# Down projection of the FFN rewritten to produce tokens on partitions, with the closing transposes and the output stores reworked to match

A Trainium2 kernel in raw Bass, reviewed for correctness before it was run.

## The reference

~~~python
import math
import jax, jax.numpy as jnp
from jax import lax
import numpy as np
D_MODEL = 1024
BATCH = 1
SEQ = 512
DEPTH = 1
HEAD_DIM = 64
NSA_HEADS = 8
NSA_GROUPS = 2
NSA_HPG = NSA_HEADS // NSA_GROUPS
CMP_LEN = 32
CMP_STRIDE = 16
CMP_HIDDEN = 2 * HEAD_DIM
SLC_BLOCK = 64
SLC_TOPN = 8
WINDOW = 256
FORCE_BONUS = 1.0e4
DIFF_HEADS = 4
FOX_HEADS = 8
N_BRANCH = 3
BRANCH_WIDTH = 512
D_FF = 2816
CONV_W = 3
Q_BLOCK = 128
EPS = 1e-6
NEG = -1.0e30
NSA_Q = NSA_HEADS * HEAD_DIM
NSA_KV = 3 * 2 * NSA_GROUPS * HEAD_DIM
NSA_GATE = 3 * NSA_HEADS
DIFF_Q = DIFF_HEADS * 2 * HEAD_DIM
DIFF_K = DIFF_HEADS * 2 * HEAD_DIM
DIFF_V = DIFF_HEADS * 2 * HEAD_DIM
FOX_Q = FOX_HEADS * HEAD_DIM
FOX_K = FOX_HEADS * HEAD_DIM
FOX_V = FOX_HEADS * HEAD_DIM
FOX_F = FOX_HEADS
MERGE_G = N_BRANCH * D_MODEL
IN_SIZES = (NSA_Q, NSA_KV, NSA_GATE, DIFF_Q, DIFF_K, DIFF_V, FOX_Q, FOX_K, FOX_V, FOX_F, MERGE_G)
D_IN = NSA_Q + NSA_KV + NSA_GATE + DIFF_Q + DIFF_K + DIFF_V + FOX_Q + FOX_K + FOX_V + FOX_F + MERGE_G
kernel_name = "hybrid_nsa_diff_fox_convffn"
def rms_norm(x, g):
    xf = x.astype(jnp.float32)
    y = xf * lax.rsqrt(jnp.mean(xf * xf, axis=-1, keepdims=True) + EPS)
    return (y * g.astype(jnp.float32)).astype(x.dtype)
def alibi_slopes(n):
    return jnp.asarray(2.0 ** (-8.0 * np.arange(1, n + 1) / n), jnp.float32)
def masked_softmax(logits, mask):
    p = jax.nn.softmax(jnp.where(mask, logits, NEG), axis=-1)
    return jnp.where(mask, p, 0.0)
def unblock(y):
    y = jnp.moveaxis(y, 0, 1)
    return y.reshape((y.shape[0], y.shape[1] * y.shape[2]) + y.shape[3:])
def compress(raw, pe, w1, w2, idx):
    B = raw.shape[0]
    G, hd = raw.shape[2], raw.shape[3]
    nc, L = idx.shape
    blocks = raw[:, idx] + pe[:, None, :]
    flat = jnp.transpose(blocks, (0, 1, 3, 2, 4)).reshape(B, nc, G, L * hd)
    return jax.nn.gelu(flat @ w1) @ w2
def nsa_attention(q, k_cmp, v_cmp, k_slc, v_slc, k_win, v_win, gate_logits, cmp_end):
    B, S, H, hd = q.shape
    G, R = NSA_GROUPS, NSA_HPG
    nc = k_cmp.shape[1]
    ns = S // SLC_BLOCK
    n_sel = min(SLC_TOPN, ns)
    slopes = alibi_slopes(H).reshape(G, R)
    c_start = jnp.arange(nc) * CMP_STRIDE
    s_start = jnp.arange(ns) * SLC_BLOCK
    overlap = ((c_start[:, None] < s_start[None, :] + SLC_BLOCK)
               & (c_start[:, None] + CMP_LEN > s_start[None, :])).astype(jnp.float32)
    kb = jnp.transpose(k_slc.reshape(B, ns, SLC_BLOCK, G, hd), (0, 3, 1, 2, 4))
    vb = jnp.transpose(v_slc.reshape(B, ns, SLC_BLOCK, G, hd), (0, 3, 1, 2, 4))
    pad = ((0, 0), (WINDOW, 0), (0, 0), (0, 0))
    kw_pad = jnp.pad(k_win, pad)
    vw_pad = jnp.pad(v_win, pad)
    gather = jax.vmap(jax.vmap(lambda blocks, ix: blocks[ix]))
    blk_ids = jnp.arange(ns)
    sl = slopes[None, :, :, None]
    def chunk(c):
        t0 = c * Q_BLOCK
        tpos = t0 + jnp.arange(Q_BLOCK)
        qg = lax.dynamic_slice_in_dim(q, t0, Q_BLOCK, axis=1).reshape(B, Q_BLOCK, G, R, hd)
        dist_c = tpos[:, None] - cmp_end[None, :]
        s_c = jnp.einsum('btgrd,bngd->bgrtn', qg, k_cmp).astype(jnp.float32)
        s_c = s_c - sl[..., None] * dist_c.astype(jnp.float32)
        p_c = masked_softmax(s_c, dist_c >= 0)
        o_c = jnp.einsum('bgrtn,bngd->btgrd', p_c.astype(v_cmp.dtype), v_cmp)
        imp = jnp.einsum('bgrtn,nj->bgtj', p_c, overlap)
        cur = tpos // SLC_BLOCK
        causal_blk = blk_ids[None, :] <= cur[:, None]
        forced = ((blk_ids[None, :] == 0) | (blk_ids[None, :] == cur[:, None])
                  | (blk_ids[None, :] == cur[:, None] - 1))
        score = jnp.where(causal_blk, jnp.where(forced, imp + FORCE_BONUS, imp), NEG)
        sel = lax.top_k(score, n_sel)[1]
        ks = gather(kb, sel)
        vs = gather(vb, sel)
        spos = sel[..., None] * SLC_BLOCK + jnp.arange(SLC_BLOCK)
        dist_s = (tpos[None, None, :, None, None] - spos)[:, :, None]
        s_s = jnp.einsum('btgrd,bgtnkd->bgrtnk', qg, ks).astype(jnp.float32)
        s_s = s_s - sl[..., None, None] * dist_s.astype(jnp.float32)
        m = n_sel * SLC_BLOCK
        p_s = masked_softmax(s_s.reshape(B, G, R, Q_BLOCK, m),
                             (dist_s >= 0).reshape(B, G, 1, Q_BLOCK, m))
        o_s = jnp.einsum('bgrtm,bgtmd->btgrd', p_s.astype(vs.dtype),
                         vs.reshape(B, G, Q_BLOCK, m, hd))
        kw = lax.dynamic_slice_in_dim(kw_pad, t0, Q_BLOCK + WINDOW, axis=1)
        vw = lax.dynamic_slice_in_dim(vw_pad, t0, Q_BLOCK + WINDOW, axis=1)
        wpos = t0 - WINDOW + jnp.arange(Q_BLOCK + WINDOW)
        dist_w = tpos[:, None] - wpos[None, :]
        mask_w = (wpos[None, :] >= 0) & (dist_w >= 0) & (dist_w < WINDOW)
        s_w = jnp.einsum('btgrd,bsgd->bgrts', qg, kw).astype(jnp.float32)
        s_w = s_w - sl[..., None] * dist_w.astype(jnp.float32)
        p_w = masked_softmax(s_w, mask_w)
        o_w = jnp.einsum('bgrts,bsgd->btgrd', p_w.astype(vw.dtype), vw)
        gc = jax.nn.sigmoid(lax.dynamic_slice_in_dim(gate_logits, t0, Q_BLOCK, axis=1)
                            .reshape(B, Q_BLOCK, 3, G, R, 1))
        o = gc[:, :, 0] * o_c + gc[:, :, 1] * o_s + gc[:, :, 2] * o_w
        return o.reshape(B, Q_BLOCK, H * hd)
    return unblock(lax.map(chunk, jnp.arange(S // Q_BLOCK)))
def diff_attention(q, k, v, lam):
    B, S, H = q.shape[0], q.shape[1], q.shape[2]
    slopes = alibi_slopes(H)[None, :, None, None, None]
    kpos = jnp.arange(S)
    def chunk(c):
        t0 = c * Q_BLOCK
        tpos = t0 + jnp.arange(Q_BLOCK)
        qc = lax.dynamic_slice_in_dim(q, t0, Q_BLOCK, axis=1)
        dist = tpos[:, None] - kpos[None, :]
        s = jnp.einsum('bthcd,bshcd->bhcts', qc, k).astype(jnp.float32)
        s = s - slopes * dist.astype(jnp.float32)
        p = masked_softmax(s, dist >= 0)
        a = p[:, :, 0] - lam * p[:, :, 1]
        return jnp.einsum('bhts,bshe->bthe', a.astype(v.dtype), v)
    return unblock(lax.map(chunk, jnp.arange(S // Q_BLOCK)))
def forgetting_attention(q, k, v, log_f):
    S = q.shape[1]
    F = jnp.transpose(jnp.cumsum(log_f, axis=1), (0, 2, 1))
    kpos = jnp.arange(S)
    def chunk(c):
        t0 = c * Q_BLOCK
        tpos = t0 + jnp.arange(Q_BLOCK)
        qc = lax.dynamic_slice_in_dim(q, t0, Q_BLOCK, axis=1)
        Fc = lax.dynamic_slice_in_dim(F, t0, Q_BLOCK, axis=2)
        s = jnp.einsum('bthd,bshd->bhts', qc, k).astype(jnp.float32)
        s = s + Fc[..., :, None] - F[..., None, :]
        p = masked_softmax(s, tpos[:, None] >= kpos[None, :])
        return jnp.einsum('bhts,bshd->bthd', p.astype(v.dtype), v)
    return unblock(lax.map(chunk, jnp.arange(S // Q_BLOCK)))
def conv_ffn(h, w_up, conv_w, conv_b, w_down):
    S = h.shape[1]
    u, g = jnp.split(h @ w_up, 2, axis=-1)
    up = jnp.pad(u, ((0, 0), (CONV_W - 1, 0), (0, 0)))
    uc = conv_b
    for j in range(CONV_W):
        uc = uc + conv_w[j] * up[:, j:j + S]
    return (jax.nn.gelu(uc) * g) @ w_down
def setup_inputs(seed: int = 0) -> dict:
    key = jax.random.key(seed)
    ks = jax.random.split(key, 24)
    f32 = jnp.float32
    n = lambda k, shape, scale: (jax.random.normal(k, shape, f32) * scale)
    gain = lambda k, shape: 1.0 + 0.02 * jax.random.normal(k, shape, f32)
    L, hd = CMP_LEN, HEAD_DIM
    return {
        "x": jax.random.normal(ks[0], (BATCH, SEQ, D_MODEL), f32),
        "attn_norm_g": gain(ks[1], (DEPTH, D_MODEL)),
        "w_in": n(ks[2], (DEPTH, D_MODEL, D_IN), D_MODEL ** -0.5),
        "nsa_q_g": gain(ks[3], (DEPTH, hd)),
        "nsa_k_g": gain(ks[4], (DEPTH, 3, hd)),
        "cmp_pe": n(ks[5], (DEPTH, 2, L, hd), 0.02),
        "cmp_w1": n(ks[6], (DEPTH, 2, L * hd, CMP_HIDDEN), (L * hd) ** -0.5),
        "cmp_w2": n(ks[7], (DEPTH, 2, CMP_HIDDEN, hd), CMP_HIDDEN ** -0.5),
        "diff_q_g": gain(ks[8], (DEPTH, hd)),
        "diff_k_g": gain(ks[9], (DEPTH, hd)),
        "diff_lam": n(ks[10], (DEPTH, 4, hd), 0.1),
        "diff_subln_g": gain(ks[11], (DEPTH, 2 * hd)),
        "fox_q_g": gain(ks[12], (DEPTH, hd)),
        "fox_k_g": gain(ks[13], (DEPTH, hd)),
        "fox_b": jax.random.uniform(ks[14], (DEPTH, FOX_HEADS), f32, 1.0, 4.0),
        "w_br": n(ks[15], (DEPTH, N_BRANCH, BRANCH_WIDTH, D_MODEL), BRANCH_WIDTH ** -0.5),
        "w_o": n(ks[16], (DEPTH, D_MODEL, D_MODEL), D_MODEL ** -0.5),
        "ffn_norm_g": gain(ks[17], (DEPTH, D_MODEL)),
        "w_up": n(ks[18], (DEPTH, D_MODEL, 2 * D_FF), D_MODEL ** -0.5),
        "conv_w": n(ks[19], (DEPTH, CONV_W, D_FF), CONV_W ** -0.5),
        "conv_b": n(ks[20], (DEPTH, D_FF), 0.02),
        "w_down": n(ks[21], (DEPTH, D_FF, D_MODEL), D_FF ** -0.5),
    }
def reference(x, attn_norm_g, w_in, nsa_q_g, nsa_k_g, cmp_pe, cmp_w1, cmp_w2,
              diff_q_g, diff_k_g, diff_lam, diff_subln_g, fox_q_g, fox_k_g, fox_b,
              w_br, w_o, ffn_norm_g, w_up, conv_w, conv_b, w_down):
    B, S, D = x.shape
    hd = HEAD_DIM
    scale = hd ** -0.5
    split_points = [int(v) for v in np.cumsum(IN_SIZES)[:-1]]
    nc = (S - CMP_LEN) // CMP_STRIDE + 1
    cmp_idx = jnp.arange(nc)[:, None] * CMP_STRIDE + jnp.arange(CMP_LEN)[None, :]
    cmp_end = cmp_idx[:, -1]
    h = x
    for l in range(DEPTH):
        a = rms_norm(h, attn_norm_g[l])
        (nq, nkv, ngate, dq, dk, dv, fq, fk, fv, ff, mg) = jnp.split(a @ w_in[l], split_points, axis=-1)
        qa = rms_norm(nq.reshape(B, S, NSA_HEADS, hd), nsa_q_g[l]) * scale
        kv = nkv.reshape(B, S, 3, 2, NSA_GROUPS, hd)
        k_cmp = rms_norm(compress(kv[:, :, 0, 0], cmp_pe[l, 0], cmp_w1[l, 0], cmp_w2[l, 0], cmp_idx),
                         nsa_k_g[l, 0])
        v_cmp = compress(kv[:, :, 0, 1], cmp_pe[l, 1], cmp_w1[l, 1], cmp_w2[l, 1], cmp_idx)
        k_slc = rms_norm(kv[:, :, 1, 0], nsa_k_g[l, 1])
        k_win = rms_norm(kv[:, :, 2, 0], nsa_k_g[l, 2])
        o_a = nsa_attention(qa, k_cmp, v_cmp, k_slc, kv[:, :, 1, 1], k_win, kv[:, :, 2, 1],
                            ngate.reshape(B, S, 3, NSA_HEADS), cmp_end)
        lam_init = 0.8 - 0.6 * math.exp(-0.3 * l)
        lv = diff_lam[l].astype(jnp.float32)
        lam = jnp.exp(jnp.sum(lv[0] * lv[1])) - jnp.exp(jnp.sum(lv[2] * lv[3])) + lam_init
        qb = rms_norm(dq.reshape(B, S, DIFF_HEADS, 2, hd), diff_q_g[l]) * scale
        kb = rms_norm(dk.reshape(B, S, DIFF_HEADS, 2, hd), diff_k_g[l])
        ob = diff_attention(qb, kb, dv.reshape(B, S, DIFF_HEADS, 2 * hd), lam)
        o_b = (rms_norm(ob, diff_subln_g[l]) * (1.0 - lam_init)).reshape(B, S, BRANCH_WIDTH)
        qc = rms_norm(fq.reshape(B, S, FOX_HEADS, hd), fox_q_g[l]) * scale
        kc = rms_norm(fk.reshape(B, S, FOX_HEADS, hd), fox_k_g[l])
        log_f = jax.nn.log_sigmoid((ff + fox_b[l]).astype(jnp.float32))
        o_c = forgetting_attention(qc, kc, fv.reshape(B, S, FOX_HEADS, hd), log_f).reshape(B, S, BRANCH_WIDTH)
        gates = jax.nn.sigmoid(mg.reshape(B, S, N_BRANCH, D))
        merged = (gates[:, :, 0] * (o_a @ w_br[l, 0]) + gates[:, :, 1] * (o_b @ w_br[l, 1])
                  + gates[:, :, 2] * (o_c @ w_br[l, 2]))
        h = h + merged @ w_o[l]
        h = h + conv_ffn(rms_norm(h, ffn_norm_g[l]), w_up[l], conv_w[l], conv_b[l], w_down[l])
    return h
_drawn_inputs = setup_inputs
def setup_inputs(seed=0):
    import zlib
    import numpy as np
    out = dict(_drawn_inputs(seed))
    spreads = {}
    factors = {'attn_norm_g': 3.057,
     'nsa_q_g': 8.0,
     'nsa_k_g': 8.0,
     'cmp_pe': 8.0,
     'diff_q_g': 7.556,
     'diff_k_g': 6.541,
     'diff_subln_g': 6.041,
     'fox_q_g': 8.0,
     'fox_k_g': 8.0,
     'ffn_norm_g': 3.997,
     'conv_b': 5.638}
    for name, (base, spread) in spreads.items():
        noise = np.random.default_rng([zlib.crc32(name.encode()), seed]).standard_normal(out[name].shape)
        drawn = base * np.exp(spread * noise) if base else spread * noise
        out[name] = __import__('jax').numpy.asarray(drawn.astype(out[name].dtype))
    for name, factor in factors.items():
        out[name] = (out[name] * factor).astype(out[name].dtype)
    return out
~~~

## The kernel before

This version passed the check below.

Parts that the change does not touch are left out, as marked.

~~~python
import concourse.bass as bass
from concourse import mybir
from contextlib import ExitStack
P = 128
S = 512
D = 1024
HD = 64
TT = S // P
KD = D // P
D_FF = 2816
NF = D_FF // P
NCMP = 31
EPS = 1e-6
LAM_INIT = 0.2
BLOCK = 2048
RING = 3
C_ATTN, C_FFN = 0, 8
C_CONVW = 16
C_CONVB = C_CONVW + 3 * NF
C_SUBLN = C_CONVB + NF
C_QG = C_SUBLN + 1
C_KG = C_QG + 3
C_PE = C_KG + 5
C_LAM = C_PE + 32
C_FOXB = C_LAM + 4 * HD
C_END = C_FOXB + 8
K_ID, K_D, K_W, K_M, K_DC, K_SEL, K_VALID, K_U = 0, 128, 640, 1152, 1280, 1408, 2432, 2433
K_END = 3329
NSA, DIFF, FOX = 0, 1, 2
PROJ = {NSA: ["cmp", "small", "nq0", "nq1", "slc", "win"],
        DIFF: ["dq0", "dq1", "dk0", "dk1", "dv0", "dv1"],
        FOX: ["fq0", "fq1", "fk0", "fk1", "fv0", "fv1"]}
BLOCKS = [(NSA, PROJ[NSA][0])]
# ... lines 34 to 38 left out
BI = {n: i for i, n in enumerate(BLOCKS)}
B_UP = len(BLOCKS)
N_UP = D_FF // 256
B_DOWN = B_UP + 2 * N_UP
N_DOWN = NF // 2
N_BLOCKS = B_DOWN + N_DOWN
assert B_UP % 2 == 0
LN_EXP = "natural_log_exp_and_others"
# ... lines 47 to 57 left out
GATE_STEPS = KD * 3
FILL = KD * GATE_STEPS
HEAD_FILL = {NSA: 24, DIFF: 4, FOX: 4}
# ... lines 61 to 64 left out
def attention_events(m):
    U = len(units_of(m))
# ... lines 67 to 125 left out
def build(nc, x, wblk, w1, w2, params, consts, out):
    f32, f32r = mybir.dt.float32, mybir.dt.float32r
    ACT, ALU, AX = mybir.ActivationFunctionType, mybir.AluOpType, mybir.AxisListType
    KB = 1024
    place, results = {}, [0] * 8
    def plan(key, bank):
        place[key] = (bank, results[bank])
        results[bank] += 1
# ... lines 134 to 138 left out
    T_CHUNKS = {n: [0, 1] for n in ("nq0", "nq1", "slc", "win", "dq0", "dq1", "dk0", "dk1", "fq0", "fq1", "fk0", "fk1")}
    EVENTS = {m: attention_events(m) for m in (NSA, DIFF, FOX)}
# ... lines 141 to 145 left out
    for m in (NSA, DIFF, FOX):
# ... lines 147 to 162 left out
        for e in EVENTS[m]:
# ... lines 164 to 166 left out
            elif e[0] == "S":
                plan(("S", m, e[1]), 6 + e[1] % 2)
            elif e[0] == "G":
                for f in range(e[1], e[2]):
                    if f % GATE_STEPS == 0:
                        plan(("G", m, f // GATE_STEPS), f // GATE_STEPS % 2)
            elif e[0] == "A":
                plan_t(("A", m, e[1]))
            elif e[0] == "O":
                plan(("O", m, e[1]), 2 + pv_index(m, e[1]) % 2)
            elif e[0] == "SC":
                plan(("SC", e[1]), 7)
            elif e[0] == "TC":
                plan_t(("TC", e[1]))
            elif e[0] == "OC":
                plan(("OC", e[1], 0), 2)
                plan(("OC", e[1], 1), 3)
            elif e[0] == "OT":
                plan_t(("OT", m, e[1]))
            elif e[0] == "P":
                name = PROJ[m + 1][0]
                if e[2] == 0:
                    plan(("P", m + 1, name, e[1]), (BI[(m + 1, name)] % 2) * 2 + e[1])
        for c in range(KD):
            plan(("B", m, c), (2, 3, 6, 7, 4, 5, 0, 1)[c])
    for n in range(4):
        for half in range(2):
            plan(("WO", n, half), (n % 2) * 2 + half)
        for k in range(2 * n - 2, 2 * n):
            if k >= 0:
                plan(("N", 1, k), 4 + k % 2)
    plan(("N", 1, 6), 4)
    plan(("N", 1, 7), 5)
    plan(("R",), 6)
    up0 = list(results)
    for b in range(4):
        results[b] += N_UP
    for d in range(KD):
        plan(("Y", d), d)
    for d in range(KD):
        plan(("YT", d), d)
    with ExitStack() as ctx:
        base = -(-nc.sbuf_base // 64) * 64
        used = [0]
        def at(name, shape, dt, off):
            size = 4
            for s in shape[1:]:
                size *= s
            used[0] = max(used[0], off + size)
            return nc.alloc_sbuf_tensor_at(name, shape, dt, offset=base + off)
        aT_h = at("aT_h", [P, KD, S], f32r, 0)
        aT_l = at("aT_l", [P, KD, S], f32r, 16 * KB)
        raw = [at(f"raw{i}", [P, BLOCK], f32, (32 + 8 * i) * KB) for i in range(RING)]
        wl = [at(f"wl{i}", [P, BLOCK], f32r, (32 + 8 * i) * KB) for i in range(RING)]
        wh = [at(f"wh{i}", [P, BLOCK], f32r, (32 + 8 * (RING + i)) * KB) for i in range(2)]
        RX = (32 + 8 * (RING + 2)) * KB
        x0 = at("x0", [P, TT, D], f32, RX)
        nrm = [at(f"nrm{i}", [P, TT, 256], f32, RX + 4 * KB * i) for i in range(2)]
        prob = at("prob", [P, 6, S], f32, RX)
        probT = at("probT", [P, 2, S], f32, RX + 12 * KB)
        bt = at("bt", [P, 2, S], f32, RX + 12 * KB)
        hid = at("hid", [P, TT, D], f32, RX)
        RA = RX + 16 * KB
        stage = at("stage", [P, K_U], f32, RA)
# ... lines 231 to 238 left out
        V = at("V", [P, TT, S], f32, RA + 48 * KB)
# ... lines 240 to 244 left out
        RM = RA + 72 * KB
# ... lines 246 to 253 left out
        kc_hh = at("kc_hh", [P, 2, 32], f32r, RM + 14 * KB)
        kc_l = at("kc_l", [P, 2, 2, 32], f32r, RM + 14 * KB + 512)
        vblk = at("vblk", [P, 4, HD], f32, RM + 15 * KB)
        sq = at("sq", [P, 2, S], f32, RA + 88 * KB)
        RC = RA + 92 * KB
        slopeI = at("slopeI", [P, 8, P], f32r, RC)
        distD = at("distD", [P, S], f32r, RC + 4 * KB)
        distW = at("distW", [P, S], f32r, RC + 6 * KB)
        causal = at("causal", [P, P], f32r, RC + 8 * KB)
        sel = at("sel", [P, 8, P], f32r, RC + 9 * KB)
        later = at("later", [P, 896], f32, RC + 13 * KB)
        otok = at("otok", [P, 2, S], f32, RC + 13 * KB)
        fT = at("fT", [P, S], f32r, RC + 17 * KB)
        rstdT = at("rstdT", [P, S], f32, RC + 16 * KB)
        ones = at("ones", [P, P], f32, RC + 18 * KB)
        diag = at("diag", [P, TT, P], f32, RA + 82 * KB)
        actT_h = at("actT_h", [P, NF, S], f32r, RA)
        actT_l = at("actT_l", [P, NF, S], f32r, RA + 44 * KB)
        uc = at("uc", [P, 2, S], f32, RA + 88 * KB)
        gl = at("gl", [P, 2, S], f32, RA + 92 * KB)
        av = at("av", [P, 2, S], f32, RA + 96 * KB)
        yT = at("yT", [P, KD, S], f32, 0)
        outt = at("outt", [P, TT, D], f32, 32 * KB)
        RK = RC + 19 * KB
        ident = at("ident", [P, P], f32, RK)
        identr = at("identr", [P, P], f32r, RK + 512)
        par = at("par", [P, C_END], f32, RK + KB)
        RS = RK + KB + -(-4 * C_END // 32) * 32
        so = [RS]
        def small(name, shape, dt=f32):
            t = at(name, shape, dt, so[0])
            n = 4
            for s in shape[1:]:
                n *= s
            so[0] += -(-n // 32) * 32
            return t
        ss = small("ss", [P, TT])
        xss = small("xss", [P, TT, 2])
        sst = small("sst", [P, TT, 4])
        lnv = small("lnv", [P, 16])
        rstd = small("rstd", [P, 16])
        hss = small("hss", [P, TT, 4])
        epsc = small("epsc", [P, 1])
# ... lines 297 to 317 left out
        ps = [ctx.enter_context(nc.psum_tensor(f"ps{i}", [P, S], f32)) for i in range(8)]
        def sem(name):
            return ctx.enter_context(nc.semaphore(name))
# ... lines 321 to 360 left out
        def free(eng, key):
            b, r = place[key]
            eng.wait_ge(psum_free[b], r + 1)
        def full(eng, key):
            b, r = place[key]
            eng.wait_ge(psum_full[b], r + 1)
# ... lines 367 to 376 left out
        def used(eng, b):
# ... lines 378 to 382 left out
            else:
                eng.wait_ge(down_used, b - B_DOWN + 1)
        def bank(key):
            return ps[place[key][0]]
        hi_order = [("N", 0, k) for k in range(KD)]
# ... lines 388 to 396 left out
        QK_CHUNK = {"nq0": 0, "nq1": 2, "slc": 4, "win": 6, "dq0": 0, "dq1": 2, "dk0": 4, "dk1": 6,
                    "fq0": 0, "fq1": 2, "fk0": 4, "fk1": 6}
        GAIN = {"nq0": C_QG, "nq1": C_QG, "slc": C_KG + 1, "win": C_KG + 2, "dq0": C_QG + 1, "dq1": C_QG + 1,
                "dk0": C_KG + 3, "dk1": C_KG + 3, "fq0": C_QG + 2, "fq1": C_QG + 2, "fk0": C_KG + 4, "fk1": C_KG + 4}
        NORM_JOBS = [(m, n) for m in (NSA, DIFF, FOX) for n in PROJ[m] if n in T_CHUNKS]
        NORMS = [n for m, n in NORM_JOBS]
# ... lines 403 to 426 left out
        def _(sp):
            xv = x[0].rearrange("(t p) d -> t p d", p=P)
            for t in range(TT):
                sp.dma_start(x0[:, t, :], xv[t]).then_inc(x_in[t], 16)
            sp.dma_start(ident[:, :], consts[:, K_ID:K_ID + P]).then_inc(id_in, 16)
            def load(b, cols=BLOCK):
                if b >= RING:
                    used(sp, b - RING)
                sp.dma_start(raw[b % RING][:, 0:cols], wblk[b, :, 0:cols]).then_inc(raw_in[b % RING], 16)
            load(0)
            sp.dma_start(par[:, :], params).then_inc(par_in, 16)
            load(1, KD * 32)
            sp.dma_start(stage[:, :], consts[:, 0:K_U]).then_inc(const_in, 16)
            sp.dma_start(later[:, :], consts[:, K_U:K_U + 896]).then_inc(const_in, 16)
            load(2)
            load(3)
            sp.dma_start(w1_sb[:, :, :, :], w1).then_inc(cw_in, 16)
            sp.dma_start(w2_sb[:, :, :], w2).then_inc(cw_in, 16)
            for b in range(4, BI[("wo", 2)]):
                load(b)
            sp.wait_ge(merged_ready, 2 * KD)
            sp.dma_start(hid[:, :, :], x[0].rearrange("(t p) d -> p t d", p=P)).then_inc(h_in, 16)
            for b in range(BI[("wo", 2)], N_BLOCKS):
                load(b)
            outv = out[0].rearrange("(t p) d -> p t d", p=P)
            for n in range(4):
                sp.wait_ge(out_ready, 2 * n + 2)
                sp.dma_start(outv[:, :, n * 256:(n + 1) * 256], outt[:, :, n * 256:(n + 1) * 256]).then_inc(out_done, 16)
            sp.wait_ge(out_done, 64)
        @block.scalar
        def _(act):
            links = [0]
            def link(ins):
                links[0] += 1
                ins.then_inc(act_link, 1)
                act.wait_ge(act_link, links[0])
            def split(b, piece=None):
                if b >= 2 and piece in (None, 0):
                    used(act, b - 2)
                if piece in (None, 0):
                    act.wait_ge(raw_in[b % RING], (b // RING + 1) * 16)
                if piece is None:
                    n = KD * 32 if b == BI[(NSA, "small")] else BLOCK
                    nc.scalar.activation(wh[b % 2][:, 0:n], raw[b % RING][:, 0:n], ACT.Copy).then_inc(hi_ready, 4)
                    return
                cols = slice(piece * 512, piece * 512 + 512)
                nc.scalar.activation(wh[b % 2][:, cols], raw[b % RING][:, cols], ACT.Copy).then_inc(hi_ready, 1)
            def take_hi(key, dst, src, scale):
                full(act, key)
                nc.scalar.activation(dst, src, ACT.Copy, scale=scale).then_inc(hi_taken, 1)
            def inv_rms(dst, src, width):
                rows, n = src.shape[0], src.shape[1]
                link(nc.scalar.activation(lnv[0:rows, 0:n], src, ACT.Ln, scale=1.0 / width, bias=epsc[0:rows, :]))
                nc.scalar.activation(dst, lnv[0:rows, 0:n], ACT.Exp, scale=-0.5).then_inc(rstd_ready, 1)
            def post(m, name):
                if name in T_CHUNKS:
                    w = P if name in ("slc", "win") else 256
                    n = NORMS.index(name)
                    for half in range(2):
                        full(act, ("P", m, name, half))
                        src = bank(("P", m, name, half))[:, :].rearrange("p (t c) -> p t c", t=2)
                        if name in ("slc", "win"):
                            vc = 0 if name == "slc" else P
                            nc.scalar.activation(V[:, 2 * half:2 * half + 2, vc:vc + P], src[:, :, P:], ACT.Copy)
                        nc.scalar.activation(sq[:, half, 0:2 * w].rearrange("p (t c) -> p t c", t=2), src[:, :, 0:w],
                                             ACT.Square).then_inc(sq_ready, 1)
                    act.wait_ge(hss_ready, 2 * (n + 1))
                    inv_rms(rstd[:, :], hss[:, :, :].rearrange("p t h -> p (t h)"), HD)
                elif name in ("dv0", "dv1", "fv0", "fv1"):
                    vc = 256 * int(name[2])
                    for half in range(2):
                        full(act, ("P", m, name, half))
                        b = place[("P", m, name, half)][0]
                        nc.scalar.activation(V[:, 2 * half:2 * half + 2, vc:vc + 256],
                                             ps[b][:, :].rearrange("p (t c) -> p t c", t=2), ACT.Copy).then_inc(psum_free[b], 1)
            def post_t(m, name):
                if name == "small":
# ... lines 504 to 530 left out
            def compression(name):
# ... lines 532 to 542 left out
                elif name == "nq1":
                    full(act, ("KC",))
                    nc.scalar.activation(ksq[:, :], bank(("KC",))[0:HD, 0:HD], ACT.Square).then_inc(ksq_ready, 1)
                    act.wait_ge(kss_ready, 1)
                    inv_rms(rstd[0:HD, 0:1], kss[:, :], HD)
                elif name == "slc":
                    take_hi(("KCT",), kc_hh[:, :, :], bank(("KCT",))[:, 0:64].rearrange("p (g n) -> p g n", g=2), par[:, C_KG:C_KG + 1])
                    full(act, ("F",))
                    nc.scalar.activation(fT[0:8, :], bank(("F",))[0:8, :], ACT.Copy, scale=-1.0).then_inc(hi_taken, 1)
            nc.scalar.preload_act_table_set(LN_EXP)
            act.wait_ge(eps_set, 1)
# ... lines 554 to 565 left out
            for m in (NSA, DIFF, FOX):
# ... lines 567 to 580 left out
                for e in EVENTS[m]:
# ... lines 582 to 590 left out
                    elif what == "A" and pv_index(m, j) % 2 == 1:
                        s0, n = span(units[j])
                        b = place[("A", m, j)][0]
                        full(act, ("A", m, j))
                        nc.scalar.activation(probT[:, 1, 0:n], ps[b][:, 0:n], ACT.Copy).then_inc(psum_free[b], 1)
                    elif what == "G":
                        for f in range(e[1], e[2]):
# ... lines 598 to 609 left out
                    elif what == "TC":
                        b = place[("TC", j)][0]
                        full(act, ("TC", j))
                        nc.scalar.activation(pcT[:, :, :], ps[b][:, 0:256].rearrange("p (e t) -> p e t", e=2),
                                             ACT.Copy).then_inc(psum_free[b], 1)
                    elif what == "SUB":
                        last = len(units) // TT * (j + 1) - 1
# ... lines 617 to 631 left out
                for c in range(KD):
                    if m == FOX:
                        act.wait_ge(merged_ready, KD + c + 1)
                        nc.scalar.activation(mT_h[:, c, :], merged[:, c, :], ACT.Copy, scale=0.5).then_inc(merged_hi, 1)
                    if c % 4 == 3:
                        split(BI[(m, f"br{c // 4}")] + 2)
            def squares(n):
                for t in range(TT):
                    nc.scalar.activation(sq[:, 0, 0:256], hid[:, t, n * 256:(n + 1) * 256], ACT.Square,
                                         accum_out=sst[:, t, n:n + 1]).then_inc(sst_ready, 1)
                    act.wait_ge(sst_ready, TT * n + t + 1)
            def ffn_hi(k):
                take_hi(("N", 1, k), aT_h[:, k, :], bank(("N", 1, k))[:, :], par[:, C_FFN + k:C_FFN + k + 1])
            nc.scalar.preload_act_table_set(LN_EXP)
            for n in range(4):
# ... lines 647 to 651 left out
                    squares(n)
                    split(BI[("wo", n)] + 2)
            ffn_hi(6)
            ffn_hi(7)
            squares(3)
            act.wait_ge(sums_ready, 1)
            inv_rms(rstd[:, 0:TT], ss[:, :], D)
            split(BI[("wo", 3)] + 2)
            nc.scalar.preload_act_table(ACT.Gelu_apprx_tanh)
            for i in range(N_UP):
                for c in range(2):
                    act.wait_ge(conv_done, 2 * i + (c + 1))
                    nc.scalar.activation(gl[:, c, :], uc[:, c, :], ACT.Gelu_apprx_tanh).then_inc(gelu_ready, 1)
                    if c == 0:
                        split(B_UP + 2 * i + 2)
                for c in range(2):
                    act.wait_ge(psum_free[2 + c], i + (up0[2 + c] + 1))
                    nc.scalar.activation(actT_h[:, 2 * i + c, :], av[:, c, :], ACT.Copy).then_inc(act_hi, 1)
                split(B_UP + 2 * i + 3)
            for n in range(2, N_DOWN):
                split(B_DOWN + n)
            for d in range(0, KD, 2):
                full(act, ("Y", d))
                b = place[("Y", d)][0]
                nc.scalar.activation(yT[:, d, :], ps[b][:, :], ACT.Copy).then_inc(psum_free[b], 1)
        @block.vector
        def _(dve):
            links = [0]
            def link(ins):
                links[0] += 1
                ins.then_inc(dve_link, 1)
                dve.wait_ge(dve_link, links[0])
            def split(b, piece=None):
                dve.wait_ge(hi_ready, 4 * b + (4 if piece is None else piece + 1))
                if piece is None:
                    cols = slice(0, KD * 32 if b == BI[(NSA, "small")] else BLOCK)
                else:
                    cols = slice(piece * 512, piece * 512 + 512)
                ins = nc.vector.tensor_tensor(wl[b % RING][:, cols], raw[b % RING][:, cols], wh[b % 2][:, cols].bitcast(f32), ALU.subtract)
                if piece in (None, 3):
                    ins.then_inc(lo_ready, 1)
                elif b == 0:
                    ins.then_inc(first_lo, 1)
            def take_lo(key, dst, hi, src, scale):
                dve.wait_ge(hi_taken, hi_at[key])
                b = place[key][0]
                nc.vector.scalar_tensor_tensor(dst, src, scale, hi.bitcast(f32), ALU.mult, ALU.subtract).then_inc(psum_free[b], 1)
            def post(m, name):
                if name in T_CHUNKS:
# ... lines 701 to 704 left out
                    for half in range(2):
                        dve.wait_ge(sq_ready, 2 * q + half + 1)
                        nc.vector.tensor_reduce(hss[:, 2 * half:2 * half + 2, 0:nh],
                                                sq[:, half, 0:2 * w].rearrange("p (t h c) -> p t h c", t=2, c=HD),
                                                AX.X, ALU.add).then_inc(hss_ready, 1)
                    if q >= 2:
                        full(dve, ("T", *NORM_JOBS[q - 2], 1))
                    dve.wait_ge(rstd_ready, rs_at[name])
                    for half in range(2):
# ... lines 714 to 749 left out
            def post_t(m, name):
                if name == "small":
# ... lines 752 to 756 left out
                    fb = par[:, C_FOXB:C_FOXB + 8].unsqueeze(1).to_broadcast([P, TT, 8])
                    nc.vector.tensor_tensor(logf[:, :, :], smallt[:, :, 24:32], fb, ALU.add).then_inc(small_v, 1)
                    lv = par[:, C_LAM:C_LAM + 4 * HD].rearrange("p (a b c) -> p a b c", a=2, b=2)
                    nc.vector.tensor_tensor(lprod[:, :, :], lv[:, :, 0, :], lv[:, :, 1, :], ALU.mult).then_inc(small_v, 1)
                    dve.wait_ge(small_v, 2)
                    nc.vector.tensor_reduce(lamt[:, :], lprod[:, :, :], AX.X, ALU.add).then_inc(small_v, 1)
                    dve.wait_ge(small_a, 1)
                    link(nc.vector.tensor_scalar(gsm[:, :, :], gsm[:, :, :], 1.0, None, ALU.add))
# ... lines 765 to 790 left out
            def compression(name):
                if name == "nq1":
                    dve.wait_ge(ksq_ready, 1)
                    nc.vector.tensor_reduce(kss[:, :], ksq[:, :], AX.X, ALU.add).then_inc(kss_ready, 1)
                    link(nc.vector.memset(vblk[:, :, :], 0.0))
                    full(dve, ("VC",))
# ... lines 797 to 817 left out
            for t in range(TT):
# ... lines 819 to 821 left out
                dve.wait_ge(xsq_ready, 2 * t + 2)
                nc.vector.tensor_tensor(ss[:, t:t + 1], xss[:, t, 0:1], xss[:, t, 1:2], ALU.add).then_inc(x_sums, 1)
                dve.wait_ge(rstd_ready, t + 1)
                nc.vector.tensor_scalar(xn0[:, t, :], x0[:, t, :], rstd[:, t:t + 1], None, ALU.mult).then_inc(xn_ready, 1)
# ... lines 826 to 833 left out
            for m in (NSA, DIFF, FOX):
# ... lines 835 to 846 left out
                for e in EVENTS[m]:
# ... lines 848 to 853 left out
                    if what == "S":
                        full(dve, ("S", m, j))
                        nc.vector.tensor_reduce(nmx[:, j:j + 1], bank(("S", m, j))[:, 0:n], AX.X, ALU.max, negate=True).then_inc(max_ready, 1)
                    elif what == "C":
                        free(dve, ("S", m, j))
                        if m == DIFF:
# ... lines 860 to 863 left out
                            link(nc.vector.tensor_scalar(dst, prob[:, (j - 1) % 4, 0:n], rl[:, j - 1:j], None, ALU.mult))
                            nc.vector.scalar_tensor_tensor(dst, prob[:, j % 4, 0:n], coef[:, j:j + 1], dst, ALU.mult, ALU.add).then_inc(comb_ready, 1)
                        else:
                            link(nc.vector.reciprocal(rl[:, j:j + 1], lsum[:, j:j + 1]))
# ... lines 868 to 874 left out
                    elif what == "O":
# ... lines 876 to 878 left out
                        if m == NSA:
                            free(dve, ("OC", i, h % 2) if kind == "slc" else ("O", m, j - 1))
                            nc.vector.scalar_tensor_tensor(dst, ps[b][:, 0:HD], coef[:, j:j + 1], dst, ALU.mult, ALU.add).then_inc(psum_free[b], 1)
                        elif m == DIFF:
                            nc.vector.tensor_copy(otok[:, i % 2, h * P:(h + 1) * P], ps[b][:, 0:P]).then_inc(psum_free[b], 1)
# ... lines 884 to 910 left out
                    elif what == "SUB":
                        dve.wait_ge(sub_sq, j + 1)
                        nc.vector.tensor_reduce(hss[:, j, :], sq[:, 0, :].rearrange("p (h c) -> p h c", c=P), AX.X, ALU.add).then_inc(sub_sums, 1)
                    elif what == "SUN":
                        dve.wait_ge(rstd_ready, rs_at[("SUB", j)])
# ... lines 916 to 930 left out
                for c in range(KD):
# ... lines 932 to 935 left out
                    if m > NSA and c >= 2:
                        dve.wait_ge(merged_ready, (m - 1) * KD + c - 1)
                    nc.vector.scalar_tensor_tensor(dst, gate[:, c, :], 1.0, ps[pb][:, :], ALU.add, ALU.mult).then_inc(psum_free[pb], 1)
                    if m == FOX and c > 0:
                        merged_part(c - 1)
# ... lines 941 to 948 left out
            for n in range(4):
                for half in range(2):
                    full(dve, ("WO", n, half))
                    b = place[("WO", n, half)][0]
                    dst = hid[:, 2 * half:2 * half + 2, n * 256:(n + 1) * 256]
                    nc.vector.tensor_tensor(dst, ps[b][:, :].rearrange("p (t c) -> p t c", t=2), dst, ALU.add).then_inc(psum_free[b], 1)
                for k in range(max(0, 2 * n - 2), 2 * n):
                    ffn_lo(k)
# ... lines 957 to 960 left out
            dve.wait_ge(sst_ready, 4 * TT)
            nc.vector.tensor_reduce(ss[:, :], sst[:, :, :], AX.X, ALU.add).then_inc(sums_ready, 1)
            dve.wait_ge(rstd_ready, rs_at[("N", 1)])
            for t in range(TT):
                nc.vector.tensor_scalar(diag[:, t, :], ident[:, :], rstd[:, t:t + 1], None, ALU.mult).then_inc(diag_ready, 1)
            split(BI[("wo", 3)] + 2)
            full(dve, ("R",))
            nc.vector.tensor_copy(rstdT[:, :], bank(("R",))[:, :]).then_inc(psum_free[6], 1)
            free(dve, ("R",))
            for i in range(N_UP):
                for c in range(2):
# ... lines 972 to 977 left out
                    nc.vector.tensor_scalar(uc[:, c, :], un[:, c, :], tap(2), par[:, 2 * i + (C_CONVB + c):2 * i + (C_CONVB + c) + 1],
                                            ALU.mult, ALU.add).then_inc(conv_step, 1)
                    dve.wait_ge(conv_step, 4 * i + (2 * c + 1))
                    nc.vector.scalar_tensor_tensor(uc[:, c, 1:S], un[:, c, 0:S - 1], tap(1), uc[:, c, 1:S], ALU.mult,
                                                   ALU.add).then_inc(conv_step, 1)
                    dve.wait_ge(conv_step, 4 * i + (2 * c + 2))
                    nc.vector.scalar_tensor_tensor(uc[:, c, 2:S], un[:, c, 0:S - 2], tap(0), uc[:, c, 2:S], ALU.mult,
                                                   ALU.add).then_inc(conv_done, 1)
                dve.wait_ge(conv_done, 2 * i + 2)
                split(B_UP + 2 * i + 2)
                for c in range(2):
                    dve.wait_ge(psum_full[2 + c], i + (up0[2 + c] + 1))
                    dve.wait_ge(glr_ready, 2 * i + (c + 1))
                    nc.vector.tensor_tensor(av[:, c, :], gl[:, c, :], ps[2 + c][:, :], ALU.mult).then_inc(psum_free[2 + c], 1)
                for c in range(2):
                    dve.wait_ge(act_hi, 2 * i + (c + 1))
                    nc.vector.tensor_tensor(actT_l[:, 2 * i + c, :], av[:, c, :], actT_h[:, 2 * i + c, :].bitcast(f32),
                                            ALU.subtract).then_inc(act_lo, 1)
                split(B_UP + 2 * i + 3)
            for n in range(2, N_DOWN):
                split(B_DOWN + n)
            def finish(d):
                full(dve, ("YT", d))
                cols = slice(d * P, (d + 1) * P)
                nc.vector.tensor_tensor(outt[:, :, cols], bank(("YT", d))[:, :].rearrange("p (t c) -> p t c", t=TT), hid[:, :, cols],
                                        ALU.add).then_inc(out_ready, 1)
            for d in range(KD):
                if d % 2 == 1:
                    full(dve, ("Y", d))
                    b = place[("Y", d)][0]
                    nc.vector.tensor_copy(yT[:, d, :], ps[b][:, :]).then_inc(psum_free[b], 1)
                if d >= 2:
                    finish(d - 2)
            finish(KD - 2)
            finish(KD - 1)
        @block.gpsimd
        def _(pool):
            pool.wait_ge(const_in, 32)
            pool.wait_ge(psum_full[7], 1)
            nc.gpsimd.tensor_copy(valid[:, :], stage[:, K_VALID:K_VALID + 1])
            nc.gpsimd.tensor_copy(identr[:, :], stage[:, K_ID:K_ID + P])
            nc.gpsimd.tensor_copy(distD[:, :], stage[:, K_D:K_D + S])
            nc.gpsimd.tensor_copy(distW[:, :], stage[:, K_W:K_W + S])
            nc.gpsimd.tensor_copy(causal[:, :], stage[:, K_M:K_M + P])
            for h in range(8):
                nc.gpsimd.tensor_scalar(biasC[:, :, h, :], stage[:, K_DC:K_DC + P].rearrange("p (t n) -> p t n", t=TT), SLOPES8[h], None, ALU.mult)
            nc.gpsimd.memset(kc_l[:, :, :, :].bitcast(f32), 0.0)
            nc.gpsimd.tensor_copy(sel[:, :, :].rearrange("p h n -> p (h n)"), stage[:, K_SEL:K_SEL + 1024])
            nc.gpsimd.memset(fT[:, :].bitcast(f32), 0.0)
            for h in range(8):
                ins = nc.gpsimd.tensor_scalar(slopeI[:, h, :], stage[:, K_ID:K_ID + P], SLOPES8[h], None, ALU.mult)
            ins.then_inc(const_ready, 1)
            for m in (DIFF, FOX):
                for c in range(KD):
                    free(pool, ("B", m, c))
                    free(pool, ("B", NSA, c))
                    if m == FOX:
                        pool.wait_ge(merged_ready, c + 1)
                    nc.gpsimd.tensor_tensor(merged[:, c, :], merged[:, c, :], bt[:, c % 2, :], ALU.add).then_inc(merged_ready, 1)
            pool.wait_ge(psum_free[6], place[("R",)][1] + 1)
            for i in range(N_UP):
# ... lines 1039 to 1042 left out
        def _(pe):
# ... lines 1044 to 1048 left out
            def done(key, ins):
                ins.then_inc(psum_full[place[key][0]], 1)
            def passes(dst, a_h, a_l, b_h, b_l, start, stop):
                nc.tensor.matmul(dst, a_h, b_h, start=start, stop=False)
                nc.tensor.matmul(dst, a_h, b_l, start=False, stop=False)
                return nc.tensor.matmul(dst, a_l, b_h, start=False, stop=stop)
            def weights(b, k, cols):
                pe.wait_ge(lo_ready, b + 1)
                return [w[:, 0:k * cols].rearrange("p (k c) -> p k c", k=k) for w in (wh[b % 2], wl[b % RING])]
# ... lines 1058 to 1268 left out
            for n in range(4):
# ... lines 1270 to 1273 left out
                for half, t, ks in steps:
# ... lines 1275 to 1277 left out
                    for k in ks:
                        pe.wait_ge(merged_lo, k + 1)
                        ins = passes(bk[:, t * 256:(t + 1) * 256], mT_h[:, k, rows], mT_l[:, k, rows], h[:, k], l[:, k], k == 0, k == KD - 1)
                    if t == 1:
                        done(key, ins)
                for k in range(max(0, 2 * n - 2), 2 * n):
                    ffn_transposes(k)
            def up_chunk(i, b, c, ks=range(KD), first=False):
                blk = B_UP + 2 * i + b
                h, l = [w[:, :].rearrange("p (k c) -> p k c", k=KD) for w in (wh[blk % 2], wl[blk % RING])]
                bk = 2 * b + c
                if ks[0] == 0:
                    pe.wait_ge(psum_free[bk], i + up0[bk])
                cols = slice(c * P, (c + 1) * P)
                for k in ks:
                    if first:
                        free(pe, ("N", 1, k))
                    ins = passes(ps[bk][:, :], h[:, k, cols], l[:, k, cols], aT_h[:, k], aT_l[:, k], k == 0, k == KD - 1)
                if ks[-1] == KD - 1:
                    ins.then_inc(psum_full[bk], 1)
            pe.wait_ge(lo_ready, B_UP + 1)
            up_chunk(0, 0, 0, range(6), first=True)
            ffn_transposes(6)
            ffn_transposes(7)
            up_chunk(0, 0, 1, range(6))
            up_chunk(0, 0, 0, (6, 7), first=True)
            up_chunk(0, 0, 1, (6, 7))
            pe.wait_ge(diag_ready, TT + 1)
            bk = begin(("R",))
            for t in range(TT):
                ins = nc.tensor.matmul(bk[:, t * P:(t + 1) * P], ones[:, :], diag[:, t, :], start=True, stop=True)
            done(("R",), ins)
            pe.wait_ge(lo_ready, B_UP + 2)
            for c in range(2):
                up_chunk(0, 1, c)
            for i in range(1, N_UP):
                for b in range(2):
                    pe.wait_ge(lo_ready, 2 * i + (B_UP + b + 1))
                    for c in range(2):
                        up_chunk(i, b, c)
            def finish(d):
                free(pe, ("Y", d))
                transposes(("YT", d), [yT[:, d, t * P:(t + 1) * P] for t in range(TT)])
            def down(n):
                first, last = n == 0, n == N_DOWN - 1
                blk = B_DOWN + n
                pe.wait_ge(lo_ready, n + (B_DOWN + 1))
                pe.wait_ge(act_lo, 2 * n + 2)
                h, l = [w[:, :].rearrange("p (k c) -> p k c", k=2) for w in (wh[blk % 2], wl[blk % RING])]
                acts = [[t[:, 2 * n + k, :] for t in (actT_h, actT_l)] for k in range(2)]
                for d in range(KD):
                    if first:
                        begin(("Y", d))
                    cols = slice(d * P, (d + 1) * P)
                    for k in range(2):
                        ins = passes(ps[d][:, :], h[:, k, cols], l[:, k, cols], acts[k][0], acts[k][1], first and k == 0, last and k == 1)
                    if last:
                        done(("Y", d), ins)
                        if d >= 2:
                            finish(d - 2)
                if not last:
                    ins.then_inc(down_used, 1)
            for n in range(N_DOWN):
                down(n)
            finish(KD - 2)
            finish(KD - 1)
def pack_params(np, a):
    def cols(v):
        return v.reshape(-1, P).T
    def twice(v):
        return np.concatenate([v, v])[:, None]
    conv = a["conv_w"][0].reshape(3, NF, P).transpose(2, 1, 0).reshape(P, 3 * NF)
    pe = [a["cmp_pe"][0, i].reshape(16, P).T for i in range(2)]
    rows = [np.broadcast_to(v.reshape(1, -1), (P, v.size)) for v in (a["diff_lam"][0], a["fox_b"][0])]
    gains = [a["nsa_q_g"][0], a["diff_q_g"][0], a["fox_q_g"][0], a["nsa_k_g"][0, 0], a["nsa_k_g"][0, 1], a["nsa_k_g"][0, 2],
             a["diff_k_g"][0], a["fox_k_g"][0]]
    parts = [cols(a["attn_norm_g"][0]), cols(a["ffn_norm_g"][0]), conv, cols(a["conv_b"][0]), cols(a["diff_subln_g"][0])]
    out = np.concatenate(parts + [twice(g) for g in gains] + pe + rows, axis=1)
    assert out.shape == (P, C_END)
    return np.ascontiguousarray(out)
def pack_constants(np):
    far = -1e30
    c = np.zeros((P, K_END), np.float32)
    p = np.arange(P)[:, None]
    col = np.arange(S)[None, :]
    c[:, K_ID:K_ID + P] = np.eye(P)
    dist = 384 + p - col
# ... lines 1365 to 1404 left out
def kernel(**inputs):
# ... lines 1406 to 1418 left out
    args = [nc.dram_tensor(n, v.shape, mybir.dt.from_np(v.dtype), kind="ExternalInput").ap() for n, v in arrays.items()]
    args.append(nc.dram_tensor("out", (1, S, D), mybir.dt.float32, kind="ExternalOutput").ap())
# ... lines 1421 to 1424 left out
~~~

## The change

The down projection now uses the activations `actT_h`/`actT_l` as the stationary operand and the split weights as the moving one. Each of the eight PSUM banks then ends up holding 128 tokens by 512 output columns, already in output layout. This removes the `yT` staging buffer, the ScalarE/VectorE evacuations into it and the 32 closing PE transposes. VectorE adds the residual straight from the bank into `outt`, and each finished half row block is stored by its own DMA while the remaining banks complete.

~~~diff
--- before.py
+++ after.py
@@ -202,10 +202,8 @@
     for b in range(4):
         results[b] += N_UP
     for d in range(KD):
         plan(("Y", d), d)
-    for d in range(KD):
-        plan(("YT", d), d)
     with ExitStack() as ctx:
         base = -(-nc.sbuf_base // 64) * 64
         used = [0]
         def at(name, shape, dt, off):
@@ -271,9 +269,8 @@
         actT_l = at("actT_l", [P, NF, S], f32r, RA + 44 * KB)
         uc = at("uc", [P, 2, S], f32, RA + 88 * KB)
         gl = at("gl", [P, 2, S], f32, RA + 92 * KB)
         av = at("av", [P, 2, S], f32, RA + 96 * KB)
-        yT = at("yT", [P, KD, S], f32, 0)
         outt = at("outt", [P, TT, D], f32, 32 * KB)
         RK = RC + 19 * KB
         ident = at("ident", [P, P], f32, RK)
         identr = at("identr", [P, P], f32r, RK + 512)
@@ -448,12 +445,13 @@
             sp.dma_start(hid[:, :, :], x[0].rearrange("(t p) d -> p t d", p=P)).then_inc(h_in, 16)
             for b in range(BI[("wo", 2)], N_BLOCKS):
                 load(b)
             outv = out[0].rearrange("(t p) d -> p t d", p=P)
-            for n in range(4):
-                sp.wait_ge(out_ready, 2 * n + 2)
-                sp.dma_start(outv[:, :, n * 256:(n + 1) * 256], outt[:, :, n * 256:(n + 1) * 256]).then_inc(out_done, 16)
-            sp.wait_ge(out_done, 64)
+            for d in range(KD):
+                t, cols = d // 2, slice(d % 2 * S, d % 2 * S + S)
+                sp.wait_ge(out_ready, d + 1)
+                sp.dma_start(outv[:, t, cols], outt[:, t, cols]).then_inc(out_done, 16)
+            sp.wait_ge(out_done, 16 * KD)
         @block.scalar
         def _(act):
             links = [0]
             def link(ins):
@@ -669,12 +667,8 @@
                     nc.scalar.activation(actT_h[:, 2 * i + c, :], av[:, c, :], ACT.Copy).then_inc(act_hi, 1)
                 split(B_UP + 2 * i + 3)
             for n in range(2, N_DOWN):
                 split(B_DOWN + n)
-            for d in range(0, KD, 2):
-                full(act, ("Y", d))
-                b = place[("Y", d)][0]
-                nc.scalar.activation(yT[:, d, :], ps[b][:, :], ACT.Copy).then_inc(psum_free[b], 1)
         @block.vector
         def _(dve):
             links = [0]
             def link(ins):
@@ -995,22 +989,12 @@
                                             ALU.subtract).then_inc(act_lo, 1)
                 split(B_UP + 2 * i + 3)
             for n in range(2, N_DOWN):
                 split(B_DOWN + n)
-            def finish(d):
-                full(dve, ("YT", d))
-                cols = slice(d * P, (d + 1) * P)
-                nc.vector.tensor_tensor(outt[:, :, cols], bank(("YT", d))[:, :].rearrange("p (t c) -> p t c", t=TT), hid[:, :, cols],
-                                        ALU.add).then_inc(out_ready, 1)
             for d in range(KD):
-                if d % 2 == 1:
-                    full(dve, ("Y", d))
-                    b = place[("Y", d)][0]
-                    nc.vector.tensor_copy(yT[:, d, :], ps[b][:, :]).then_inc(psum_free[b], 1)
-                if d >= 2:
-                    finish(d - 2)
-            finish(KD - 2)
-            finish(KD - 1)
+                t, cols = d // 2, slice(d % 2 * S, d % 2 * S + S)
+                full(dve, ("Y", d))
+                nc.vector.tensor_tensor(outt[:, t, cols], bank(("Y", d))[:, :], hid[:, t, cols], ALU.add).then_inc(out_ready, 1)
         @block.gpsimd
         def _(pool):
             pool.wait_ge(const_in, 32)
             pool.wait_ge(psum_full[7], 1)
@@ -1314,34 +1298,28 @@
                 for b in range(2):
                     pe.wait_ge(lo_ready, 2 * i + (B_UP + b + 1))
                     for c in range(2):
                         up_chunk(i, b, c)
-            def finish(d):
-                free(pe, ("Y", d))
-                transposes(("YT", d), [yT[:, d, t * P:(t + 1) * P] for t in range(TT)])
             def down(n):
                 first, last = n == 0, n == N_DOWN - 1
                 blk = B_DOWN + n
                 pe.wait_ge(lo_ready, n + (B_DOWN + 1))
                 pe.wait_ge(act_lo, 2 * n + 2)
                 h, l = [w[:, :].rearrange("p (k c) -> p k c", k=2) for w in (wh[blk % 2], wl[blk % RING])]
-                acts = [[t[:, 2 * n + k, :] for t in (actT_h, actT_l)] for k in range(2)]
                 for d in range(KD):
                     if first:
                         begin(("Y", d))
-                    cols = slice(d * P, (d + 1) * P)
+                    rows, cols = slice(d // 2 * P, d // 2 * P + P), slice(d % 2 * S, d % 2 * S + S)
                     for k in range(2):
-                        ins = passes(ps[d][:, :], h[:, k, cols], l[:, k, cols], acts[k][0], acts[k][1], first and k == 0, last and k == 1)
+                        f = 2 * n + k
+                        ins = passes(ps[d][:, :], actT_h[:, f, rows], actT_l[:, f, rows], h[:, k, cols], l[:, k, cols],
+                                     first and k == 0, last and k == 1)
                     if last:
                         done(("Y", d), ins)
-                        if d >= 2:
-                            finish(d - 2)
                 if not last:
                     ins.then_inc(down_used, 1)
             for n in range(N_DOWN):
                 down(n)
-            finish(KD - 2)
-            finish(KD - 1)
 def pack_params(np, a):
     def cols(v):
         return v.reshape(-1, P).T
     def twice(v):
~~~

## The check

The check is the build for the chip, then a run in the instruction-level simulator with its race detector on. The run must end, and the outputs must be finite and agree with the reference within bounds. The ways it can end:

A. it passes
B. a data race: two accesses to the same memory (SBUF, PSUM or DRAM) that nothing orders, a PSUM bank conflict among them
C. a semaphore race: a wait that different increments can meet, or an increment or clear that is not ordered with a wait and can change what the wait sees
D. deadlock or hang: instructions wait on each other for ever, whether the build finds the cycle, the simulator stops, or the run times out
E. NaN or inf turns up in an output or on the way
F. wrong values: finite, but they differ from the reference by more than the check allows
G. a read of memory that was never written or still holds another tile's data, or an access out of bounds
H. the build refuses the kernel: no space, an operand or instruction that the hardware rules do not allow, or a check of the builder such as low-precision accumulation
I. the chip stops the program with an error

## The review, before the run

**Matmul shapes and numerics.** `actT_h[:, f, rows]` is 128×128 and contracts over the 128 hidden units of chunk `f = 2 * n + k`. `h[:, k, cols]` is 128×512, so each result is one full bank, [128 tokens, 512 columns]. `passes` still sums hi·hi, hi·lo and lo·hi. Banks d = 0..7 cover four token tiles by two column halves, which agrees with `t, cols = d // 2, slice(d % 2 * S, ...)` in VectorE and SP. One start and one stop per bank remain. Safe.

**PSUM semaphores.** `begin(("Y", d))` and `done(("Y", d), ins)` are unchanged, and `full(dve, ("Y", d))` reads the same plan. Nothing is planned after Y, so dropping the last `psum_free` increments strands no wait. VectorE reads bank d while PE writes d+1 and later, which are different banks. Safe.

**Output semaphores.** `out_ready` gets 8 in-order increments, and SP waits for d+1. `out_done` gets 8×16 = 128, equal to `16 * KD`. `down_used` still gets 10 increments. Safe.

**SBUF reuse of `outt`.** This is the place that deserves the least trust. `outt` lies at 32 KB and is 16 KB long. `raw[i]` and `wl[i]` lie at `(32 + 8 * i) * KB`, so `outt` covers `wl[0]` (its t = 0, 1) and `wl[1]` (its t = 2, 3).

The slot of the last block follows from the block count:
- Each branch has 6 projection blocks, 4 gate blocks (1024×1024 weights at 262144 per block) and 2 `br` blocks. With 4 `wo` blocks, B_UP = 3·12 + 4 = 40, which satisfies the even-number assertion. Lines 34–38 are hidden, so this count is derived from the weight sizes.
- B_DOWN = 40 + 22 = 62, and the last block is 62 + 10 = 72. 72 % 3 = 0, so the low weights of the last block sit in `wl[0]`, under `outt` t = 0 and 1.

In the old code this overlap was harmless by column. `outt[:, :, cols]` for d touched columns d·128..d·128+127, which share bytes with `l[:, k, cols]` of the same d. PE had finished with those before `("YT", d)` could become full, and later d read other columns.

In the new code the column halves are read again for every token tile:
- d = 0: VectorE writes `outt[:, 0, 0:512]`, bytes 0–2 KB of `wl[0]`, which is `l[:, 0, 0:512]`. PE reads those bytes at d = 2, 4 and 6.
- d = 1: the write covers `l[:, 0, 512:1024]`, which PE reads at d = 3, 5 and 7.
- d = 2 and 3: the writes cover `l[:, 1, :]`, which PE reads at d = 4 to 7.

VectorE's only wait before its write is `full(dve, ("Y", d))`, which says that bank d is done. PE waits for nothing from VectorE inside `down(n)` after `pe.wait_ge(act_lo, ...)`, apart from `begin` in the first block. Nothing orders the `outt` write against PE's later reads.

The timing does not hide it. VectorE has finished its splits and stands at the wait. One bank takes six 512-column matmuls and one add covers 512 elements, so the write for d = 0 falls about when PE works on d = 1, before its reads at d = 2. The low weights would also be replaced by output values, so the numbers would be wrong too. The race detector should report the unordered access first.

If the hidden list gave a last slot of 1, the write at d = 4 would meet the read at d = 6. Only slot 2 would be safe.

**Other overlaps.** `wh` lies at 56–72 KB, outside `outt`. `hid` and `actT` are also clear of it. The `wl[1]` half of `outt` was last read by block 70, before the last block started. The region at 0 that `yT` left free is unused.

Chances: A 5, B 88, C 1, D 1, E 0.5, F 3, G 0.5, H 0.5, I 0.5.

Forecast: B

## The result

The version failed with a data race.

~~~text
RaceCondition: Single-core race (core 0)
WRITE(outt_109) without proper synchronization with prior op READ(wl0_54) which is PE instruction #5705, but this WRITE is only synchronized with PE instructions through #5697.
Prior Instruction I-11029 :  PE Matmult out=[dt.float32@ps2_set:[[512, 128], [1, 512]]] in=[dt.float32r@wl0_54_set:[[2048, 128], [1, 512]], dt.float32r@actT_h_104_set+10368:[[11264, 128], [1, 128]]] start_tensor_calc=False stop_tensor_calc=False tile_size=(128, 128) tile_position=(0, 0) 
Current Instruction I-3813 : DVE TensorTensor wait:S[psum_full0]>=39 out=[dt.float32@outt_109_set:[[4096, 128], [1, 512]]] in=[dt.float32@ps0_set:[[512, 128], [1, 512]], dt.float32@hid_65_set:[[4096, 128], [1, 512]]] op=AluOpType.add  update:S[out_ready]++1
~~~

## The repair

A later version passed the same check. Against the failing version:

~~~diff
--- before.py
+++ after.py
@@ -264,19 +264,19 @@
         fT = at("fT", [P, S], f32r, RC + 17 * KB)
         rstdT = at("rstdT", [P, S], f32, RC + 16 * KB)
         ones = at("ones", [P, P], f32, RC + 18 * KB)
         diag = at("diag", [P, TT, P], f32, RA + 82 * KB)
         actT_h = at("actT_h", [P, NF, S], f32r, RA)
         actT_l = at("actT_l", [P, NF, S], f32r, RA + 44 * KB)
         uc = at("uc", [P, 2, S], f32, RA + 88 * KB)
         gl = at("gl", [P, 2, S], f32, RA + 92 * KB)
         av = at("av", [P, 2, S], f32, RA + 96 * KB)
-        outt = at("outt", [P, TT, D], f32, 32 * KB)
+        outt = at("outt", [P, TT, D], f32, 0)
         RK = RC + 19 * KB
         ident = at("ident", [P, P], f32, RK)
         identr = at("identr", [P, P], f32r, RK + 512)
         par = at("par", [P, C_END], f32, RK + KB)
         RS = RK + KB + -(-4 * C_END // 32) * 32
         so = [RS]
         def small(name, shape, dt=f32):
             t = at(name, shape, dt, so[0])
             n = 4
~~~

## Why

**The fault.** Two places together cause it. The layout line `outt = at("outt", [P, TT, D], f32, 32 * KB)` was left unchanged by the edit. It lies over the weight ring `wl = [at(f"wl{i}", [P, BLOCK], f32r, (32 + 8 * i) * KB) ...]`. Row tiles t = 0, 1 of `outt` share the bytes of `wl[0]`, and t = 2, 3 share those of `wl[1]`. The edit then changed who reads and writes which columns, and when.

Before the edit, `outt[:, :, cols]` for step d covered columns d·128 to d·128 + 127. In `wl[0]` these are the same bytes as `l[:, k, cols]` of that d. PE read them only for bank d, and it issued `finish(d)`'s transposes after that bank's matmuls. VectorE waited for `("YT", d)`, so its write came after the last reader.

After the edit, bank d uses `rows` for d // 2 and `cols` for d % 2, so each half of the weight columns is read by four banks. VectorE now writes as soon as `full(dve, ("Y", d))` holds, which covers PE only up to the end of bank d.

**The message, counted out.**
- The write is on d = 0. It waits on `psum_full0`, reads `ps0`, and writes `outt` at offset 0, 512 columns, which is `outt[:, 0, 0:512]`.
- The read's output is `ps2`, so d = 2. The `actT_h` offset is 10368 = 20·512 + 128, so f = 20, n = 10, k = 0 with rows 128–255. `N_DOWN` is 11, so n = 10 is the last block.
- The weight operand is `wl0` at offset 0, 512 columns, which is `l[:, 0, 0:512]`. This confirms that the last block sits in slot 0.
- `actT_h` with `wl0` and both start and stop False is the second matmul of `passes`.
- Each bank takes 2·3 = 6 matmuls. If #5697 closes bank 0, bank 1 is #5698–5703 and bank 2 starts at #5704. The hi·lo pass of k = 0 is then #5705, which is the number in the message.

Nothing in `down(n)` makes PE wait for VectorE between #5697 and #5705, so the two accesses are unordered.

By the same arithmetic, d = 1 meets the reads at d = 3, 5, 7, and d = 2, 3 meet the `l[:, 1, :]` reads at d = 4 to 7. The message reports only the first pair.

**The repair.** It is one line: `outt` moves from `32 * KB` to 0. There it covers exactly the 16 KB of `aT_h`, a region the change had freed by dropping `yT`. PE's last reads of `aT_h` are in `up_chunk`, and PE issues all of those before `down(0)`. The Trainium skill's page on PSUM says matmuls complete in program order. A `psum_full` increment on a bank of the last `down` therefore covers every earlier read of `aT_h`. The ScalarE and VectorE work on `aT_h` comes before those reads.

This cures the fault rather than silencing the check, because `outt` and the down weights no longer share a byte. The early per-bank add and store survive. The PSUM plan, the matmul operands and the output semaphores were not changed by the repair, so none of them needed mending.

**Not settled.** No run shows what values the failing version would have produced. Whether some left-out allocation also touches bytes 0–16 KB cannot be read here; the passing run speaks against a conflict.

## On a chip

It could do harm: VectorE can write residual sums over the low halves of the weights before PE reads them for later token tiles, giving finite but wrong outputs. The Trainium skill's architecture page says the engines run in parallel and that unsynchronised access to the same memory is a real hazard; the missing order is read from the code, and no chip run is shown.

## The review in hindsight

The review named the fault, the place and the letter. The deciding step was to lay `outt` over the ring by byte address and then ask, for each d, which later d reads the same bytes: "PE reads those bytes at d = 2, 4 and 6." The tool's pair is exactly the first of these, the d = 0 write against the d = 2 read.

Comparing with the old indexing was equally useful. It explained why the same overlap had passed before, "harmless by column", and so why an untouched allocation line became the cause.

The last slot was derived from block counts with part of the list left out. The review also covered the other slots, and the message's `wl0` confirms slot 0.

One argument is weaker than it is put: "The timing does not hide it." It compares a count of matmuls with a count of elements and works out no durations. The forecast did not need it, since the missing wait is enough for the race detector. The statement that the numbers would be wrong too was not run.

## What to carry to other kernels

When a loop's operands are swapped or its indexing turned round, list every buffer that shares bytes with them, including allocations the change does not touch. An overlap may have been safe only because each step wrote the bytes it alone had read. For each write into reused memory, find the last reader on each engine under the new loop order and check that the semaphore waited on is raised after that reader completes. A wait on one bank's completion says nothing about reads issued for later banks.
